# A change to a kernel

A Trainium2 kernel in Tile for eight cores. Each change is traced through the code before it is run; then its result is given, and at the end why.

## The inputs

From the reference program:

~~~python
D_MODEL = 1024
BATCH = 1
SEQ = 256
DEPTH = 2
N_MIXERS = 2
N_MEM = 256
HEAD_DIM = 64
MIX_WIDTH = D_MODEL
MEM_HEADS = 4
MEM_WIDTH = MEM_HEADS * HEAD_DIM
TOK_WIDTH = MIX_WIDTH - MEM_WIDTH
DIFF_HEADS = TOK_WIDTH // (2 * HEAD_DIM)
DIFF_V_DIM = 2 * HEAD_DIM
DIFF_WIDTH = DIFF_HEADS * DIFF_V_DIM
QK_A = DIFF_HEADS * 2 * HEAD_DIM
WIN_Q_HEADS = TOK_WIDTH // HEAD_DIM
WIN_GROUP = 3
WIN_KV_HEADS = WIN_Q_HEADS // WIN_GROUP
WIN_Q_WIDTH = WIN_Q_HEADS * HEAD_DIM
WIN_KV_WIDTH = WIN_KV_HEADS * HEAD_DIM
WIN_WIDTH = WIN_Q_WIDTH
WINDOW = 128
BLOCK = 128
D_FF = 2816
A_IN = 2 * QK_A + DIFF_WIDTH + MEM_WIDTH
B_IN = WIN_Q_WIDTH + 2 * WIN_KV_WIDTH + MEM_WIDTH
N_A = (DEPTH + 1) // 2
N_B = DEPTH // 2
DN_ALPHA = (2 * DEPTH) ** 0.25
DN_BETA = (8 * DEPTH) ** -0.25
LN_EPS = 1e-5
NEG = -1e30
kernel_name = 'hybrid_diffattn_swa_gqa_memory_macaron_deepnorm'
~~~

The reference program's inputs, by name, type and shape, before any split over the cores:

~~~text
x: bfloat16 [1, 256, 1024]
mem: bfloat16 [1, 256, 1024]
ffn1_w13: bfloat16 [2, 1024, 5632]
ffn1_w2: bfloat16 [2, 2816, 1024]
ln1_g: bfloat16 [2, 1024]
ln1_b: bfloat16 [2, 1024]
w_mem_kv: bfloat16 [2, 1024, 512]
w_out: bfloat16 [2, 1024, 1024]
ln2_g: bfloat16 [2, 1024]
ln2_b: bfloat16 [2, 1024]
ffn2_w13: bfloat16 [2, 1024, 5632]
ffn2_w2: bfloat16 [2, 2816, 1024]
ln3_g: bfloat16 [2, 1024]
ln3_b: bfloat16 [2, 1024]
a_w_in: bfloat16 [1, 1024, 2560]
a_lambda_q1: bfloat16 [1, 64]
a_lambda_k1: bfloat16 [1, 64]
a_lambda_q2: bfloat16 [1, 64]
a_lambda_k2: bfloat16 [1, 64]
a_subln_g: bfloat16 [1, 128]
b_w_in: bfloat16 [1, 1024, 1536]
b_sink: bfloat16 [1, 12]
~~~

## The kernel

This version passes the check below.

~~~python
import math
import numpy as np
import ml_dtypes
import concourse.bass as bass
from concourse import mybir
ALU = mybir.AluOpType
AF = mybir.ActivationFunctionType
BF = mybir.dt.bfloat16
F32 = mybir.dt.float32
FR = mybir.dt.float32r
HF = mybir.dt.float16
I32 = mybir.dt.int32
PE = mybir.EngineType.PE
D = 1024
FF = 2816
FS = FF // 8
ALPHA = 4.0 ** 0.25
EPS = 1e-5
EPS_LN = EPS / (ALPHA * ALPHA)
NEG = -1e30
G8 = [list(range(8))]
def input_shard_spec():
    ax = ("core_a", "core_b", "hbm")
    return {"ffn1_w2": (None, ax, None), "ffn2_w2": (None, ax, None), "w_out": (None, ax, None)}
def _slopes(n):
    return 2.0 ** (-8.0 * np.arange(1, n + 1) / n)
def _const_table():
    t = np.zeros((8, 128, 8), np.float32)
    sa, sb = _slopes(6), _slopes(12)
    for c in range(8):
        unit = c < 6
        t[c, :, 0] = 1.0 if unit else 0.0
        t[c, :, 1] = 0.0 if unit else 1.0
        t[c, :, 2] = -8.0 * sa[c] if unit else 0.0
        t[c, :, 3] = -8.0 * sb[2 * c] if unit else 0.0
        t[c, :, 4] = -8.0 * sb[2 * c + 1] if unit else 0.0
        t[c, :, 5] = NEG if unit else 0.0
        t[c, :, 6] = EPS if unit else 1.0
    return t
def kernel(tc, ins, outs):
    nc = tc.nc
    ve, sc, gp, sy = nc.vector, nc.scalar, nc.gpsimd, nc.sync
    last = {}
    class pe:
        @staticmethod
        def matmul(*a, **k):
            last["pe"] = nc.tensor.matmul(*a, **k)
        @staticmethod
        def transpose(*a, **k):
            last["pe"] = nc.tensor.transpose(*a, **k)
    pid = nc.partition_id()
    is_mem = (pid + 2) // 8
    ctab = nc.inline_tensor(_const_table(), name="core_table")
    ident_d = nc.inline_tensor(np.eye(128).astype(ml_dtypes.bfloat16), name="ident_tab")
    from contextlib import ExitStack
    sc.preload_act_table_set("exp_and_others")
    es = ExitStack()
    with es:
        wp = es.enter_context(tc.sbuf_pool(name="w", bufs=1))
        wk = es.enter_context(tc.sbuf_pool(name="wk", bufs=2))
        pp = es.enter_context(tc.psum_pool(name="pp", bufs=1))
        def T(shape, dt, name):
            return wp.tile(shape, dt, name=name)
        es.enter_context(tc.manual_schedule())
        def dep(ins_, key):
            tc.add_manual_dep(ins_.ins, last[key].ins.name, mybir.DependencyInfo(mybir.DependencyClass.Sync, mybir.DependencyReason.DATA), reason="pace")
        x_nat = wp.tile([128, 2, D], BF, name="x_nat", tag="nat", bufs=1)
        sy.dma_start(out=x_nat[:, 0, :], in_=ins["x"][0, 0:128, :])
        ident = T([128, 128], BF, "ident")
        sc.dma_start(out=ident[:], in_=ident_d[:, :])
        cst = T([128, 8], F32, "cst")
        rows = T([128, 128], BF, "rows")
        lamv = T([128, 4, 64], BF, "lamv")
        sinkt = T([128, 16], BF, "sinkt")
        w13 = {}
        w2 = {}
        def load_ffn(l, n, kp):
            src = ins[f"ffn{n}_w13"]
            t = wp.tile([128, 8, 768], BF, name=f"w13_{l}{n}", tag="w13", bufs=3)
            gp.memset(t[:, :, 352:384], 0.0)
            gp.memset(t[:, :, 736:768], 0.0)
            w13[l, n] = t
            u = wp.tile([128, 3, D], BF, name=f"w2_{l}{n}", tag="w2", bufs=3)
            w2[l, n] = u
            for k0 in range(0, 8, kp):
                for j in range(2):
                    s = src[l, 128 * k0:128 * (k0 + kp), bass.ds(pid * FS + j * FF, FS)]
                    yield sy.dma_start(out=t[:, k0:k0 + kp, 384 * j:384 * j + FS], in_=s.rearrange("(k p) f -> p k f", p=128))
            s = ins[f"ffn{n}_w2"]
            yield sy.dma_start(out=u[:, 0:2, :], in_=s[l, 0:256, :].rearrange("(k p) d -> p k d", p=128))
            yield sy.dma_start(out=u[0:96, 2, :], in_=s[l, 256:352, :])
        def cols(src2d, off, n, out):
            return sy.dma_start(out=out, in_=src2d[:, bass.ds(off, n)].rearrange("(k p) f -> p k f", p=128))
        for _ in load_ffn(0, 1, 2):
            pass
        sy.dma_start(out=x_nat[:, 1, :], in_=ins["x"][0, 128:256, :])
        gb_names = ["ln1_g", "ln2_g", "ln3_g", "ln1_b", "ln2_b", "ln3_b"]
        gp.memset(rows[:], 0.0)
        for i, nm in enumerate(gb_names):
            sy.dma_start(out=rows[16 * i:16 * i + 16, :], in_=ins[nm][:, :].rearrange("l (c p) -> (l c) p", p=128))
        sy.dma_start(out=rows[96:97, :], in_=ins["a_subln_g"][:, :])
        sy.dma_start(out=cst[:], in_=ctab[bass.ds(pid, 1), :, :].rearrange("o p f -> (o p) f"))
        wb, wob = {}, {}
        def load_mix(l):
            par = pid % 2
            src = ins["a_w_in" if l == 0 else "b_w_in"][0]
            q = wp.tile([128, 8, 128], BF, name=f"wq{l}", tag="wq", bufs=2)
            kv = [wp.tile([128, 8, 128], BF, name=f"w{c}{l}", tag=f"w{c}", bufs=2) for c in "kv"]
            wob[l] = wp.tile([128, D], BF, name=f"wob{l}", tag="wob", bufs=2)
            wb[l] = (q, *kv)
            offs = (pid * 128 + 768, pid * 128 + 1536) if l == 0 else ((pid // 3) * 128 + 768, (pid // 3) * 128 + 1024)
            with tc.If(pid < 6) as br:
                for t, o in zip(kv, offs):
                    cols(src, o, 128, t[:])
            with br.Else():
                for t, o in zip(kv, (par * 128, par * 128 + 256)):
                    cols(ins["w_mem_kv"][l], o, 128, t[:])
            yield None
            yield cols(src, pid * 128 + is_mem * (1536 if l == 0 else 512), 128, q[:])
            yield sy.dma_start(out=wob[l][:], in_=ins["w_out"][l, :, :])
        def conv_mix(l):
            a = [pid % 3 // 2, ((pid + pid // 6) % 3 + 1) // 2]
            q, *kv = wb[l]
            ts = [q]
            for t in kv:
                n = wp.tile([128, 8, 128], BF, name="wx", bufs=2)
                for s in range(2):
                    gp.tensor_copy(n[:, :, 64 * s:64 * s + 64], t[:, :, bass.ds(a[s] * 64, 64)])
                ts.append(n)
            wb[l] = ts
        mem_nat = T([128, 2, D], BF, "mem_nat")
        for h in range(2):
            sy.dma_start(out=mem_nat[:, h, :], in_=ins["mem"][0, 128 * h:128 * h + 128, :])
        for _ in load_mix(0):
            pass
        for i, nm in enumerate(["a_lambda_q1", "a_lambda_k1", "a_lambda_q2", "a_lambda_k2"]):
            sy.dma_start(out=lamv[:, i, :], in_=ins[nm][0:1, :].broadcast_to([128, 64]))
        gp.memset(sinkt[:], NEG)
        sy.dma_start(out=sinkt[:, 0:12], in_=ins["b_sink"][0:1, :].broadcast_to([128, 12]))
        def later():
            yield from load_ffn(0, 2, 4)
            yield from load_ffn(1, 1, 4)
            yield from load_mix(1)
            yield from load_ffn(1, 2, 4)
        later_it = later()
        def bulk(n):
            for _ in range(n):
                d = next(later_it, 0)
                if d not in (0, None) and "pe" in last:
                    dep(d, "pe")
        identh = T([128, 128], HF, "identh")
        onef = T([128, 128], F32, "onef")
        ones = T([128, 128], FR, "ones")
        ones128 = T([128, 128], FR, "ones128")
        dist = T([128, 2, 256], F32, "dist")
        biasA = T([128, 2, 256], F32, "biasA")
        biasB = [T([128, 2, 256], F32, f"biasB{s}") for s in range(2)]
        def consts1():
            gp.memset(onef[:], 1.0)
            gp.tensor_copy(identh[:], ident[:])
            ve.tensor_scalar(ones[:], onef[:], 1.0 / 1024.0, None, ALU.mult)
            ve.tensor_scalar(ones128[:], onef[:], 1.0 / 128.0, None, ALU.mult)
            gp.iota(dist[:], pattern=[[128, 2], [-1, 256]], base=0, channel_multiplier=1, allow_small_or_imprecise_dtypes=True)
            ve.scalar_tensor_tensor(dist[:], dist[:], -1.0, dist[:], ALU.mult, ALU.max)
            for l in range(2):
                for b in range(2):
                    gp.memset(vm[l, b][:], 0.0)
                    gp.tensor_copy(v01[l, b][:], vm[l, b][:])
        def consts2():
            ve.tensor_scalar(biasA[:], dist[:], cst[:, 2:3], None, ALU.mult)
        def consts3():
            maskw = wk.tile([128, 2, 256], F32, name="maskw", tag="Sb", bufs=2)
            ve.tensor_scalar(maskw[:], dist[:], 128.5, cst[:, 5:6], ALU.is_gt, ALU.mult)
            for s in range(2):
                ve.scalar_tensor_tensor(biasB[s][:], dist[:], cst[:, 3 + s:4 + s], maskw[:], ALU.mult, ALU.add)
        def PS(shape, dt, tag, bufs):
            return pp.tile(shape, dt, name=tag, tag=tag, bufs=bufs)
        xT0 = [T([128, 8, 128], BF, f"xT{h}") for h in range(2)]
        xor_cur = [T([128, 16, 8], BF, f"xo_i{h}") for h in range(2)]
        def x_T(h):
            ps = PS([128, 8, 128], BF, "y", 2)
            for k in range(8):
                pe.transpose(ps[:, k, :], x_nat[:, h, 128 * k:128 * k + 128], ident[:])
            (ve.tensor_copy if h == 0 else sc.copy)(xT0[h][:], ps[:])
            ve.tensor_copy(xor_cur[h][:].rearrange("p t m -> p m t"), xT0[h][:, :, bass.ds(pid * 16, 16)])
            yield
        gb = T([128, 97], F32, "gb")
        def prep_gb():
            gbps = PS([128, 97], BF, "m", 1)
            pe.transpose(gbps[:], rows[0:97, :], ident[0:97, 0:97])
            ve.tensor_copy(gb[:], gbps[:])
        def g_of(n, l):
            return gb[:, (n - 1) * 16 + l * 8:(n - 1) * 16 + l * 8 + 8]
        def b_of(n, l):
            return gb[:, 48 + (n - 1) * 16 + l * 8:48 + (n - 1) * 16 + l * 8 + 8]
        gA = T([128, 1], F32, "gA")
        nls = T([128, 1], F32, "nls")
        nsink = T([128, 2], F32, "nsink")
        psink = T([128, 2], F32, "psink")
        memT = T([128, 8, 256], BF, "memT")
        def prep_small():
            lam_init = 0.8 - 0.6 * math.exp(0.0)
            ve.tensor_scalar(gA[:], gb[:, 96:97], 1.0 - lam_init, None, ALU.mult)
            ve.tensor_scalar(gA[:], gA[:], cst[:, 0:1], cst[:, 1:2], ALU.mult, ALU.add)
            lp = T([128, 2, 64], F32, "lp")
            lsum = T([128, 2], F32, "lsum")
            lamt = T([128, 1], F32, "lamt")
            for i in range(2):
                ve.tensor_tensor(lp[:, i, :], lamv[:, 2 * i, :], lamv[:, 2 * i + 1, :], ALU.mult)
            ve.tensor_reduce(lsum[:], lp[:], mybir.AxisListType.X, ALU.add)
            lex = T([128, 2], F32, "lex")
            sc.activation(lex[:], lsum[:], AF.Exp)
            ve.tensor_tensor(lamt[:], lex[:, 1:2], lex[:, 0:1], ALU.subtract)
            ve.tensor_scalar(lamt[:], lamt[:], lam_init, None, ALU.subtract)
            ve.tensor_tensor(nls[:], lamt[:], cst[:, 0:1], ALU.mult)
            ve.tensor_copy(psink[:], sinkt[:, bass.ds(pid * 2, 2)])
            ve.tensor_scalar(nsink[:], psink[:], -1.0, None, ALU.mult)
        def prep_mem():
            for h in range(2):
                ps = PS([128, 8, 128], BF, "y", 2)
                for k in range(8):
                    pe.transpose(ps[:, k, :], mem_nat[:, h, 128 * k:128 * k + 128], ident[:])
                sc.copy(memT[:, :, 128 * h:128 * h + 128], ps[:])
                yield
        km, vm, v01 = {}, {}, {}
        for l in range(2):
            for b in range(2):
                vm[l, b] = T([128, 2, 128], F32, f"vm{l}{b}")
                v01[l, b] = T([128, 2, 128], FR, f"v01_{l}{b}")
        def mem_kv(l):
            ps = PS([128, 256], F32, "gu", 3)
            for k in range(8):
                pe.matmul(ps[:], wb[l][1][:, k, :], memT[:, k, :], start=k == 0, stop=k == 7)
            km[l] = T([128, 256], F32, f"km{l}")
            sc.activation(km[l][:], ps[:], AF.Copy, scale=cst[:, 1:2])
            for b in range(2):
                ps = PS([128, 128], F32, "gu", 3)
                for k in range(8):
                    pe.matmul(ps[:], memT[:, k, 128 * b:128 * b + 128], wb[l][2][:, k, :], start=k == 0, stop=k == 7)
                t = vm[l, b]
                ve.tensor_scalar(t[:, 0, 0:64], ps[:, 0:64], cst[:, 1:2], None, ALU.mult)
                ve.tensor_scalar(t[:, 1, 64:128], ps[:, 64:128], cst[:, 1:2], None, ALU.mult)
        NST = 6
        rz, xg = {}, {}
        for i in range(3):
            for h in range(2):
                rz[i, h] = rz[i + 3, h] = T([128, 8, 16, 8], BF, f"rz{i}{h}")
                xg[i, h] = xg[i + 3, h] = T([128, 8, 16, 8], HF, f"xg{i}{h}")
        ofin = [T([16, D], BF, f"ofin{h}") for h in range(2)]
        og = [T([128, D], BF, f"og{h}") for h in range(2)]
        shared = [t[:] for t in (*[rz[i, h] for i in range(3) for h in range(2)], *[xg[i, h] for i in range(3) for h in range(2)], *og)]
        cc = es.enter_context(tc.collective(replica_groups=G8, shared_outs=shared, sems=24))
        sem_next = iter(range(24))
        def a2a(dst, src):
            s = cc.sems[next(sem_next)]
            inc = cc.remote_dma_broadcast_einops(dst[:].rearrange("p r t m -> p r (t m)"), src[:].rearrange("p r t m -> p r (t m)"), remote_sem=s, rearrange="R p S f -> S p R f")
            cc.wait_inc(s, inc, acquire=[dst[:]])
        def ag(dst, src):
            s = cc.sems[next(sem_next)]
            inc = cc.remote_dma_broadcast_einops(dst[:].rearrange("p r t m -> p r (t m)"), src[:].rearrange("p t m -> p (t m)"), remote_sem=s, repeat="R p f -> S p R f")
            cc.wait_inc(s, inc, acquire=[dst[:]])
        def xmov(i):
            if i < 0:
                return lambda h, k: xT0[h][:, k, :]
            return lambda h, k: xg[i, h][:].rearrange("p r t m -> p (r t) m")[:, :, k]
        def evac_y(i, h, ps2, scale):
            stg = wk.tile([128, 8, 16, 8], BF, name="stg")
            for j in range(2):
                dst = stg[:].rearrange("p r t m -> p m (r t)")[:, 4 * j:4 * j + 4, :]
                if j == 1:
                    sc.activation(dst, ps2[j][:], AF.Copy, scale=scale)
                else:
                    ve.tensor_scalar(dst, ps2[j][:], scale, None, ALU.mult)
            a2a(rz[i, h], stg)
        def ffn(i, l, n, h, kouter=False):
            mov = xmov(i - 1)
            W, U = w13[l, n], w2[l, n]
            hT = wk.tile([128, 3, 128], BF, name="hT")
            gus = [PS([128, 2, 128], F32, "gu", 3) for f in range(3)]
            def elem(f):
                e = wk.tile([128, 128], F32, name="e", bufs=4)
                sc.activation(e[:], gus[f][:, 0, :], AF.Tanh, scale=0.5)
                ve.scalar_tensor_tensor(e[:], e[:], 1.0, gus[f][:, 0, :], ALU.add, ALU.mult)
                ve.tensor_tensor(hT[:, f, :], e[:], gus[f][:, 1, :], ALU.mult)
            if kouter:
                for k in range(8):
                    for f in range(3):
                        for j in range(2):
                            pe.matmul(gus[f][:, j, :], W[:, k, 384 * j + 128 * f:384 * j + 128 * f + 128], mov(h, k), start=k == 0 and j == 0, stop=k == 7 and j == 1)
                for f in range(3):
                    elem(f)
                    yield
            else:
                for f in range(3):
                    for j in range(2):
                        for k in range(8):
                            pe.matmul(gus[f][:, j, :], W[:, k, 384 * j + 128 * f:384 * j + 128 * f + 128], mov(h, k), start=k == 0, stop=k == 7)
                    elem(f)
                    yield
            ys = [PS([128, 4, 128], F32, "y", 2) for _ in range(2)]
            for f in range(3):
                r = 128 if f < 2 else 96
                for m in range(8):
                    pe.matmul(ys[m // 4][:, m % 4, :], U[0:r, f, 128 * m:128 * m + 128], hT[0:r, f, :], start=f == 0 and m % 4 == 0, stop=f == 2 and m % 4 == 3)
                if f == 1:
                    yield
            evac_y(i, h, ys, 0.25 / ALPHA)
            yield
        def ln(i, l, n, h):
            z = PS([128, 128], F32, "z", 2)
            for s in range(8):
                pe.matmul(z[:], ident[:], rz[i, h][:, s, :, :].rearrange("p t m -> p (t m)"), start=s == 0, stop=False)
            pe.matmul(z[:], ident[:], xor_cur[h][:].rearrange("p t m -> p (t m)"), start=False, stop=True)
            zz = wk.tile([128, 2, 16, 8], FR, name="zz")
            z3 = z[:].rearrange("p (t m) -> p t m", m=8)
            sc.activation(zz[:, 1], z3, AF.Square)
            sc.copy(zz[:, 0], z3)
            yield
            st = PS([128, 2, 16, 8], F32, "z", 2)
            pe.matmul(st[:].rearrange("p a t m -> p (a t m)"), ones[:], zz[:].rearrange("p a t m -> p (a t m)"), start=True, stop=True)
            mv = wk.tile([128, 2, 16], F32, name="mv")
            ve.tensor_reduce(mv[:], st[:], mybir.AxisListType.X, ALU.add)
            mean = mv[:, 0, :]
            rstd = wk.tile([128, 16], F32, name="rstd")
            y2 = wk.tile([128, 16], F32, name="y2")
            var = wk.tile([128, 16], F32, name="var")
            c = wk.tile([128, 16, 8], F32, name="cz")
            ve.tensor_tensor(y2[:], mean, mean, ALU.mult)
            ve.scalar_tensor_tensor(var[:], mv[:, 1, :], EPS_LN, y2[:], ALU.add, ALU.subtract)
            ve.tensor_scalar(rstd[:].bitcast(I32), var[:].bitcast(I32), -0.5, float(0x5F3759DF), ALU.mult, ALU.add)
            ve.tensor_tensor(c[:], z3, mean.unsqueeze(2).broadcast_to([128, 16, 8]), ALU.subtract)
            ve.tensor_tensor(y2[:], rstd[:], rstd[:], ALU.mult)
            ve.scalar_tensor_tensor(y2[:], y2[:], -0.5, var[:], ALU.mult, ALU.mult)
            ve.scalar_tensor_tensor(rstd[:], y2[:], 1.5, rstd[:], ALU.add, ALU.mult)
            ve.tensor_tensor(c[:], c[:], g_of(n, l).unsqueeze(1).broadcast_to([128, 16, 8]), ALU.mult)
            ve.tensor_tensor(y2[:], rstd[:], rstd[:], ALU.mult)
            ve.tensor_tensor(c[:], c[:], rstd[:].unsqueeze(2).broadcast_to([128, 16, 8]), ALU.mult)
            ve.scalar_tensor_tensor(y2[:], y2[:], -0.5, var[:], ALU.mult, ALU.mult)
            ve.scalar_tensor_tensor(c[:], y2[:].unsqueeze(2).broadcast_to([128, 16, 8]), 1.5, c[:], ALU.add, ALU.mult)
            bb = b_of(n, l).unsqueeze(1).broadcast_to([128, 16, 8])
            xb = T([128, 16, 8], HF, f"xb{i}{h}")
            ve.tensor_tensor(xb[:], c[:], bb, ALU.add)
            if i < NST - 1:
                ag(xg[i, h], xb)
            xor_cur[h] = xb
            yield
        qT = {l: T([128, 256], FR, f"qT{l}") for l in range(2)}
        kT = {l: T([128, 256], FR, f"kT{l}") for l in range(2)}
        def proj(i, l, h):
            mov = xmov(i - 1)
            hs = slice(128 * h, 128 * h + 128)
            for j, dst in ((1, kT[l]), (0, qT[l])):
                ps = PS([128, 128], F32, "gu", 3)
                for k in range(8):
                    pe.matmul(ps[:], wb[l][j][:, k, :], mov(h, k), start=k == 0, stop=k == 7)
                if j == 0:
                    sc.copy(dst[:, hs], ps[:])
                else:
                    ve.scalar_tensor_tensor(dst[:, hs], ps[:], cst[:, 0:1], km[l][:, hs], ALU.mult, ALU.add)
                yield
            ps = PS([128, 128], F32, "gu", 3)
            for k in range(8):
                pe.matmul(ps[:], mov(h, k), wb[l][2][:, k, :], start=k == 0, stop=k == 7)
            v = v01[l, h]
            if l == 0:
                ve.scalar_tensor_tensor(v[:, 0, :], ps[:], cst[:, 0:1], vm[l, h][:, 0, :], ALU.mult, ALU.add)
                ve.scalar_tensor_tensor(v[:, 1, :], ps[:], nls[:, 0:1], vm[l, h][:, 1, :], ALU.mult, ALU.add)
            else:
                for s in range(2):
                    cs = slice(64 * s, 64 * s + 64)
                    ve.scalar_tensor_tensor(v[:, s, cs], ps[:, cs], cst[:, 0:1], vm[l, h][:, s, cs], ALU.mult, ALU.add)
            yield
        def attn(i, l, h):
            hs = slice(128 * h, 128 * h + 128)
            nm = wk.tile([128, 2], F32, name="nm")
            sm = wk.tile([128, 2], F32, name="sm")
            P = wk.tile([128, 2, 256], HF, name="P")
            Sb = wk.tile([128, 2, 256], F32, name="Sb", tag="Sb", bufs=2)
            for s in range(2):
                ss = slice(64 * s, 64 * s + 64)
                S = PS([128, 256], F32, "gu", 3)
                pe.matmul(S[:], qT[l][ss, hs], kT[l][ss, :], start=True, stop=True)
                bias = biasA[:, h, :] if l == 0 else biasB[s][:, h, :]
                init = 3e38 if l == 0 else nsink[:, s:s + 1]
                ve.tensor_tensor_reduce(Sb[:, s, :], S[:], bias, -0.125, init, ALU.add, ALU.min, nm[:, s:s + 1])
                sc.activation(P[:, s, :], Sb[:, s, :], AF.Exp, bias=nm[:, s:s + 1], scale=-1.0, accum_out=sm[:, s:s + 1])
            if l == 1:
                sk = wk.tile([128, 2], F32, name="sk")
                for s in range(2):
                    sc.activation(sk[:, s:s + 1], psink[:, s:s + 1], AF.Exp, bias=nm[:, s:s + 1])
                ve.tensor_tensor(sm[:], sm[:], sk[:], ALU.add)
            rc = wk.tile([128, 2], F32, name="rc")
            ve.reciprocal(rc[:], sm[:])
            dg = wk.tile([128, 2, 128], HF, name="dg")
            for s in range(2):
                ve.tensor_scalar(dg[:, s, :], ident[:], rc[:, s:s + 1], None, ALU.mult)
            yield
            PTs = wk.tile([128, 2, 2, 128], FR, name="PTs")
            for s in range(2):
                PT = PS([128, 2, 128], F32, "gu", 3)
                for kb in range(2):
                    pe.matmul(PT[:, kb, :], P[:, s, 128 * kb:128 * kb + 128], dg[:, s, :], start=True, stop=True)
                (ve.tensor_copy if s == 0 else sc.copy)(PTs[:, s], PT[:])
            yield
            oT = PS([128, 128], F32, "z", 2)
            for s in range(2):
                for kb in range(2):
                    pe.matmul(oT[:], v01[l, kb][:, s, :], PTs[:, s, kb, :], start=s + kb == 0, stop=s + kb == 2)
            of = wk.tile([128, 128], HF, name="of")
            if l == 0:
                sq = wk.tile([128, 128], FR, name="sq")
                sc.activation(sq[:], oT[:], AF.Square)
                ms = PS([128, 128], F32, "m", 1)
                pe.matmul(ms[:], ones128[:], sq[:], start=True, stop=True)
                rr = wk.tile([128, 128], F32, name="rr")
                sc.activation(rr[:], ms[:], AF.Ln, scale=cst[:, 0:1], bias=cst[:, 6:7])
                sc.activation(rr[:], rr[:], AF.Exp, scale=-0.5)
                ve.scalar_tensor_tensor(of[:], oT[:], gA[:, 0:1], rr[:], ALU.mult, ALU.mult)
            else:
                ve.tensor_copy(of[:], oT[:])
            yield
            ys = [PS([128, 4, 128], F32, "y", 2) for _ in range(2)]
            for m in range(8):
                pe.matmul(ys[m // 4][:, m % 4, :], wob[l][:, 128 * m:128 * m + 128], of[:], start=True, stop=True)
            evac_y(i, h, ys, 1.0 / ALPHA)
            yield
        def final(h):
            ps = PS([16, 8, 128], HF, "y", 2)
            for m in range(8):
                pe.transpose(ps[:, m, :], xor_cur[h][:, :, m], identh[:])
            (ve.tensor_copy if h == 0 else sc.copy)(ofin[h][:].rearrange("p (m d) -> p m d", d=128), ps[:])
            s = cc.sems[next(sem_next)]
            inc = cc.remote_dma_broadcast_einops(og[h][:], ofin[h][:], remote_sem=s, repeat="R p f -> S (R p) f")
            cc.wait_inc(s, inc, acquire=[og[h][:]])
            sy.dma_start(out=outs[0][0, 128 * h:128 * h + 128, :], in_=og[h][:])
        def go(g, n=99, b=0):
            for _ in range(n):
                if next(g, 0) == 0:
                    break
            bulk(b)
        go(x_T(0))
        fa = ffn(0, 0, 1, 0, kouter=True)
        go(fa, 3)
        go(x_T(1))
        consts1()
        go(fa)
        fb = ffn(0, 0, 1, 1)
        prep_gb()
        consts2()
        for l in range(2):
            i = 3 * l
            la = ln(i, l, 1, 0)
            lb = ln(i, l, 1, 1)
            go(fb, 3)
            if l == 0:
                pm = prep_mem()
                go(pm, 1)
                go(la, 1, 1)
                go(fb, 1)
                go(la, 1, 1)
                go(fb, 1)
                go(pm, 1)
                mem_kv(l)
                prep_small()
            else:
                go(la, 1)
                go(fb, 1)
                go(la, 1)
                go(fb, 1)
                consts3()
                mem_kv(l)
            go(lb, 1, 2)
            pa, pb = proj(i + 1, l, 0), proj(i + 1, l, 1)
            go(pa, 1, 1)
            go(lb, 1)
            go(pa, 2, 1)
            if l == 0:
                sc.preload_act_table_set("natural_log_exp_and_others")
            aa, ab = attn(i + 1, l, 0), attn(i + 1, l, 1)
            go(pb, 1, 1)
            go(aa, 1)
            go(pb, 1, 1)
            go(ab, 1)
            go(pb, 1)
            go(aa, 1, 1)
            go(ab, 1, 1)
            go(aa, 1)
            go(ab, 1, 1)
            go(aa, 1)
            go(ab, 1, 1)
            if l == 0:
                sc.preload_act_table_set("exp_and_others")
            la, lb = ln(i + 1, l, 2, 0), ln(i + 1, l, 2, 1)
            fa, fb = ffn(i + 2, l, 2, 0), ffn(i + 2, l, 2, 1)
            go(la, 1)
            go(la, 1, 1)
            go(lb, 1)
            go(lb, 1)
            go(fa, 3, 2)
            go(fa, 2, 1)
            la = ln(i + 2, l, 3, 0)
            go(fb, 3, 2)
            go(la, 1)
            go(fb, 1, 1)
            go(la, 1)
            if l == 0:
                conv_mix(1)
            go(fb, 1)
            lb = ln(i + 2, l, 3, 1)
            if l == 0:
                fa, fb = ffn(i + 3, 1, 1, 0), ffn(i + 3, 1, 1, 1)
                go(fa, 1)
                go(lb, 1)
                go(fa, 1)
                go(lb, 1)
                go(fa)
            else:
                final(0)
                go(lb)
                final(1)
~~~

## The check

Each version is built for the chip and then run in the instruction-level simulator with its race detector on. The run must end, and the outputs must be finite and agree with the reference within bounds. A version can fail by a data race, a semaphore race, a deadlock, NaN or inf, wrong values, a read of memory that it has not written, or a refusal by the build. The simulator fills memory that was never written with NaN and refuses most reads of bytes that still belong to an earlier tile. Tile gives a tile its slot at its first write; tiles of one tag take their slots in the order in which the code first writes them, while other ready work may be reordered; a deadlock over slots is found when the kernel is built. The race detector takes semaphore waits and drains, with what follows from them, as order. Queue order serves between TensorE's matmuls and transposes, except in the row-tile case below; on another engine it does not order a compute instruction's write after an earlier compute instruction's read, whatever the distance. It also counts as data races, when nothing orders them, two engines on one PSUM bank and 32-partition quadrant, reads included; two matmuls from different row tiles of one tiling mode into one bank and quadrant; and two Pool instructions in which different Q7 cores both read or both write the same 16 partitions, the cores being counted from each operand's start partition. A wait on an engine's compute instruction covers its earlier compute instructions. Most reads of SBUF or PSUM bytes last written under another tensor's name are refused, padding included.

## Change 1, to the kernel above

~~~diff
--- before.py
+++ after.py
@@ -18,6 +18,7 @@
 EPS = 1e-5
 EPS_LN = EPS / (ALPHA * ALPHA)
 NEG = -1e30
+RS = (1.87661680, -1.25213725, 0.375520646)
 G8 = [list(range(8))]
 def input_shard_spec():
     ax = ("core_a", "core_b", "hbm")
@@ -91,9 +92,12 @@
             yield sy.dma_start(out=u[0:96, 2, :], in_=s[l, 256:352, :])
         def cols(src2d, off, n, out):
             return sy.dma_start(out=out, in_=src2d[:, bass.ds(off, n)].rearrange("(k p) f -> p k f", p=128))
-        for _ in load_ffn(0, 1, 2):
+        ffn0_loads = load_ffn(0, 1, 2)
+        for _ in range(8):
+            next(ffn0_loads)
+        sy.dma_start(out=x_nat[:, 1, :], in_=ins["x"][0, 128:256, :])
+        for _ in ffn0_loads:
             pass
-        sy.dma_start(out=x_nat[:, 1, :], in_=ins["x"][0, 128:256, :])
         gb_names = ["ln1_g", "ln2_g", "ln3_g", "ln1_b", "ln2_b", "ln3_b"]
         gp.memset(rows[:], 0.0)
         for i, nm in enumerate(gb_names):
@@ -109,6 +113,7 @@
             wob[l] = wp.tile([128, D], BF, name=f"wob{l}", tag="wob", bufs=2)
             wb[l] = (q, *kv)
             offs = (pid * 128 + 768, pid * 128 + 1536) if l == 0 else ((pid // 3) * 128 + 768, (pid // 3) * 128 + 1024)
+            yield cols(src, pid * 128 + is_mem * (1536 if l == 0 else 512), 128, q[:])
             with tc.If(pid < 6) as br:
                 for t, o in zip(kv, offs):
                     cols(src, o, 128, t[:])
@@ -116,7 +121,6 @@
                 for t, o in zip(kv, (par * 128, par * 128 + 256)):
                     cols(ins["w_mem_kv"][l], o, 128, t[:])
             yield None
-            yield cols(src, pid * 128 + is_mem * (1536 if l == 0 else 512), 128, q[:])
             yield sy.dma_start(out=wob[l][:], in_=ins["w_out"][l, :, :])
         def conv_mix(l):
             a = [pid % 3 // 2, ((pid + pid // 6) % 3 + 1) // 2]
@@ -131,13 +135,12 @@
         mem_nat = T([128, 2, D], BF, "mem_nat")
         for h in range(2):
             sy.dma_start(out=mem_nat[:, h, :], in_=ins["mem"][0, 128 * h:128 * h + 128, :])
-        for _ in load_mix(0):
-            pass
         for i, nm in enumerate(["a_lambda_q1", "a_lambda_k1", "a_lambda_q2", "a_lambda_k2"]):
             sy.dma_start(out=lamv[:, i, :], in_=ins[nm][0:1, :].broadcast_to([128, 64]))
         gp.memset(sinkt[:], NEG)
         sy.dma_start(out=sinkt[:, 0:12], in_=ins["b_sink"][0:1, :].broadcast_to([128, 12]))
         def later():
+            yield from load_mix(0)
             yield from load_ffn(0, 2, 4)
             yield from load_ffn(1, 1, 4)
             yield from load_mix(1)
@@ -177,6 +180,12 @@
             return pp.tile(shape, dt, name=tag, tag=tag, bufs=bufs)
         xT0 = [T([128, 8, 128], BF, f"xT{h}") for h in range(2)]
         xor_cur = [T([128, 16, 8], BF, f"xo_i{h}") for h in range(2)]
+        wz = T([128, 512], BF, "wz")
+        ve.memset(wz[:], 0.0)
+        def fill(n):
+            ps = PS([128, 512], F32, "m", 1)
+            for _ in range(n):
+                nc.tensor.matmul(ps[:], wz[:, 0:128], wz[:], start=True, stop=True)
         def x_T(h):
             ps = PS([128, 8, 128], BF, "y", 2)
             for k in range(8):
@@ -217,7 +226,7 @@
             ve.tensor_scalar(nsink[:], psink[:], -1.0, None, ALU.mult)
         def prep_mem():
             for h in range(2):
-                ps = PS([128, 8, 128], BF, "y", 2)
+                ps = PS([128, 8, 128], BF, "m", 1)
                 for k in range(8):
                     pe.transpose(ps[:, k, :], mem_nat[:, h, 128 * k:128 * k + 128], ident[:])
                 sc.copy(memT[:, :, 128 * h:128 * h + 128], ps[:])
@@ -325,18 +334,19 @@
             y2 = wk.tile([128, 16], F32, name="y2")
             var = wk.tile([128, 16], F32, name="var")
             c = wk.tile([128, 16, 8], F32, name="cz")
+            p2 = wk.tile([128, 16], F32, name="p2")
+            bc = lambda t: t.unsqueeze(2).broadcast_to([128, 16, 8])
             ve.tensor_tensor(y2[:], mean, mean, ALU.mult)
+            ve.tensor_tensor(c[:], z3, bc(mean), ALU.subtract)
             ve.scalar_tensor_tensor(var[:], mv[:, 1, :], EPS_LN, y2[:], ALU.add, ALU.subtract)
+            ve.tensor_tensor(c[:], c[:], g_of(n, l).unsqueeze(1).broadcast_to([128, 16, 8]), ALU.mult)
             ve.tensor_scalar(rstd[:].bitcast(I32), var[:].bitcast(I32), -0.5, float(0x5F3759DF), ALU.mult, ALU.add)
-            ve.tensor_tensor(c[:], z3, mean.unsqueeze(2).broadcast_to([128, 16, 8]), ALU.subtract)
             ve.tensor_tensor(y2[:], rstd[:], rstd[:], ALU.mult)
-            ve.scalar_tensor_tensor(y2[:], y2[:], -0.5, var[:], ALU.mult, ALU.mult)
-            ve.scalar_tensor_tensor(rstd[:], y2[:], 1.5, rstd[:], ALU.add, ALU.mult)
-            ve.tensor_tensor(c[:], c[:], g_of(n, l).unsqueeze(1).broadcast_to([128, 16, 8]), ALU.mult)
-            ve.tensor_tensor(y2[:], rstd[:], rstd[:], ALU.mult)
-            ve.tensor_tensor(c[:], c[:], rstd[:].unsqueeze(2).broadcast_to([128, 16, 8]), ALU.mult)
-            ve.scalar_tensor_tensor(y2[:], y2[:], -0.5, var[:], ALU.mult, ALU.mult)
-            ve.scalar_tensor_tensor(c[:], y2[:].unsqueeze(2).broadcast_to([128, 16, 8]), 1.5, c[:], ALU.add, ALU.mult)
+            ve.tensor_tensor(c[:], c[:], bc(rstd[:]), ALU.mult)
+            ve.tensor_tensor(y2[:], y2[:], var[:], ALU.mult)
+            ve.tensor_scalar(p2[:], y2[:], RS[2], RS[1], ALU.mult, ALU.add)
+            ve.tensor_tensor(p2[:], p2[:], y2[:], ALU.mult)
+            ve.scalar_tensor_tensor(c[:], bc(p2[:]), RS[0], c[:], ALU.add, ALU.mult)
             bb = b_of(n, l).unsqueeze(1).broadcast_to([128, 16, 8])
             xb = T([128, 16, 8], HF, f"xb{i}{h}")
             ve.tensor_tensor(xb[:], c[:], bb, ALU.add)
@@ -438,31 +448,33 @@
                 if next(g, 0) == 0:
                     break
             bulk(b)
+        fill(7)
         go(x_T(0))
-        fa = ffn(0, 0, 1, 0, kouter=True)
+        fa, fb = ffn(0, 0, 1, 0, kouter=True), ffn(0, 0, 1, 1)
         go(fa, 3)
         go(x_T(1))
         consts1()
+        go(fb, 2)
         go(fa)
-        fb = ffn(0, 0, 1, 1)
         prep_gb()
-        consts2()
+        bulk(1)
         for l in range(2):
             i = 3 * l
             la = ln(i, l, 1, 0)
             lb = ln(i, l, 1, 1)
-            go(fb, 3)
             if l == 0:
                 pm = prep_mem()
+                go(fb, 2)
+                go(pm, 1)
+                go(fb, 1)
+                go(la, 1, 2)
                 go(pm, 1)
                 go(la, 1, 1)
-                go(fb, 1)
-                go(la, 1, 1)
-                go(fb, 1)
-                go(pm, 1)
+                consts2()
                 mem_kv(l)
                 prep_small()
             else:
+                go(fb, 3)
                 go(la, 1)
                 go(fb, 1)
                 go(la, 1)
@@ -477,17 +489,23 @@
             if l == 0:
                 sc.preload_act_table_set("natural_log_exp_and_others")
             aa, ab = attn(i + 1, l, 0), attn(i + 1, l, 1)
+            fill(4)
             go(pb, 1, 1)
             go(aa, 1)
             go(pb, 1, 1)
             go(ab, 1)
             go(pb, 1)
+            fill(4)
             go(aa, 1, 1)
+            fill(2)
             go(ab, 1, 1)
             go(aa, 1)
+            fill(2)
             go(ab, 1, 1)
+            fill(2)
             go(aa, 1)
             go(ab, 1, 1)
+            fill(6)
             if l == 0:
                 sc.preload_act_table_set("exp_and_others")
             la, lb = ln(i + 1, l, 2, 0), ln(i + 1, l, 2, 1)
~~~

### Trace

1. The diff in order.
 - `RS` adds three constants.
 - The ffn0 loads are split 8 + rest, with the `x_nat[:, 1, :]` DMA between.
 - `load_mix` issues the q load before the `If` and no longer after it.
 - `load_mix(0)` moves from the preamble into `later()`.
 - `wz` (SBUF, 1 KiB per partition) and `fill(n)` (PSUM tag "m") are added.
 - `prep_mem` moves from tag "y" to "m".
 - `ln` gets a new `rstd` polynomial with tile `p2`.
 - The driver moves `fb` earlier, `consts2` later, adds `bulk(1)`, reshuffles `pm`/`la`, and adds `fill` calls around attention.

2. Split load. `load_ffn(0, 1, 2)` has `kp` = 2, so `k0` = 0, 2, 4, 6 with two `j` each: eight yields, then two for w2. Eight `next` calls issue exactly the w13 pieces; the `for` drains the two w2 loads. The first `next` also runs both memsets and sets `w13[0, 1]` and `w2[0, 1]`. All ten are issued before `ffn` names them.

3. Does `load_mix(0)` come early enough? It has three steps: q (which also sets `wb[0]` and `wob[0]`), then the `If` with kv and `yield None`, then wob. Draws before `mem_kv(0)`: `bulk(1)` gives 1, `go(la, 1, 2)` gives 3, `go(la, 1, 1)` gives 4. The kv loads are issued at draw 2, so `wb[0][1]` has a writer before `mem_kv(0)`. q (draw 1) precedes `proj`, wob (draw 3) precedes the last attention stage.

4. Does the shift by three starve a later consumer? The total is 3 + 6 + 6 + 3 + 6 = 24.
 - Draws continue: `go(lb, 1, 2)` 6, `go(pa, 1, 1)` 7, `go(pa, 2, 1)` 8, `go(pb, 1, 1)` 9. ffn(0,2) is complete at 9, before `ffn(2, ...)`.
 - The second pb gives 10, then `aa`, `ab`, `ab`, `ab` with b=1 give 14, and `la` gives 15: ffn(1,1) complete.
 - `go(fa, 3, 2)` gives 17 and `go(fa, 2, 1)` gives 18: `load_mix(1)` complete, with kv at 17, before `conv_mix(1)`.
 - `go(fb, 3, 2)` 20, `go(fb, 1, 1)` 21, then in l = 1 `go(lb, 1, 2)` 23 and `go(pa, 1, 1)` 24: ffn(1,2) complete before `ffn(5, ...)`.
 The fourth w13 tile takes the slot of `w13_01` at draw 19, long after both ffn(0) halves were written into the program. No missing key and no slot cycle.

5. The moved `dep`. The q DMA now gets an edge from `last["pe"]`, an instruction already written (by then `prep_gb`'s transpose). That transpose needs `rows` and `ident`, whose DMAs precede q on the sync queue. No cycle. The kv step yields `None` and gets no edge.

6. `fb` interleaved. Its five yields split 2 + 2 + 1. Tag "gu", three slots: fa's three accumulators are all read by `elem` within `go(fa, 3)`; fb's f = 0 and f = 1 then take freed slots, and nothing else uses "gu" before f = 2. Tag "y": `x_T(0)`, `x_T(1)`, fa's two `ys`, fb's two `ys`, in that order; fa's are released by `evac_y` in `go(fa)`, before fb writes its own. `hT` has two slots for fa and fb; `e` has four, each freed by its own chain. fb reads `xT0[1]`, written by `x_T(1)` before `go(fb, 2)`. Every first write follows the code that frees its slot.

7. Tag "m", one bank. The `fill` tile is [128, 512] F32 = 2048 bytes; `prep_mem`'s is 8·128·2 = 2048 bytes. Banks: 3 + 2 + 2 + 1 = 8, unchanged.
 - `fill(7)` reads `wz`, which `ve.memset` wrote under that name; only TensorE writes the bank, and its writes land in issue order as the Trainium skill's PSUM page states.
 - `prep_gb` and both `prep_mem` halves then take the slot in code order, each freed by a copy.
 - In attention at l = 0, `ms` is written in aa's third stage; the following `fill(2)` waits for `AF.Ln` to read it. Ln needs only `ms`, `cst` and the act queue, so PE resumes; then ab's `ms` waits on fill, which is PE work. No cycle.
 - Does fill's `start=True` clear another group's bits? The same page limits the clearing to the output's bank, and no group is open in "m" then.
 Operands are legal: 128 × 128 stationary, 128 × 512 moving, bf16, fp32 out. No one reads the zeros.

8. `ln`. The seed y0 is as before; u = var·y0². `p2` = (RS[2]·u + RS[1])·u, and the last op gives (p2 + RS[0])·c, where c = (z − mean)·g·y0. At u = 1 the sum is 1.8766168 − 1.25213725 + 0.375520646 = 1.0000002. The coefficients lie near 15/8, −10/8, 3/8, the second-order series. A seed error near 3.4 percent puts u within about 7 percent of 1, so the cubic remainder, 5/16·0.07³, is about 1e-4, below bf16 and fp16 rounding. `g` is applied once, y0 once.

9. `ln` ordering. Could VectorE's read of `z3` meet ScalarE's reads of that bank? It needs `mean`, from `mv`, from `st`, from `zz`, which both ScalarE reads wrote. That chain orders them. `p2` is written before each read; `y2` is rewritten after `var` reads it, and Tile generates those waits. The single PSUM input per instruction is kept.

10. Remaining moves. `consts2` needs `dist` and `cst`, and `biasA` is first read in `attn`. `prep_mem` finishes `memT` (two `go(pm, 1)`) before `mem_kv(0)`. `prep_small` follows `prep_gb`. Collective calls still total 12 + 10 + 2 = 24 against 24 semaphores, in the same order on every core, and the chain protecting reuse of `rz` and `xg` across three stages is untouched.

11. No fault was found. The riskiest new access is `mem_kv(0)` reading weights that now come from the lazy loader; `go(la, 1, 2)`, which reaches draw 3, closes it. The next is the shared "m" bank, closed by the reader of `ms` needing nothing that stands behind the fill. The forecast is a pass.

Verdict before the run: it passes the check (chance of passing: 86 in 100).

### Result

The version passed the check.

## Why change 1 passed

A near version deadlocked:

~~~text
concourse.bass_interp.DeadlockException: Deadlock detected!
Tile y_434 (needed by I-435, InstMatmult from kernel.py::51) is waiting for a slot of tag 'y' (without tag= or offset=, a tile's tag is its name) of pool 'pp' (bufs=2); all of that tag's slots are held by y_416, y_417.
If the tiles on a line above must be live at the same time, raise bufs= for their tag or give some of them another tag.
Core 0, ins I-436, InstMatmult from kernel.py::51 deadlocked waiting for instruction I-435, InstMatmult from kernel.py::51 to start in instruction I-436
[cut]
~~~

From that version to this one:

~~~diff
--- before.py
+++ after.py
@@ -227,5 +227,5 @@
         def prep_mem():
             for h in range(2):
-                ps = PS([128, 8, 128], BF, "y", 2)
+                ps = PS([128, 8, 128], BF, "m", 1)
                 for k in range(8):
                     pe.transpose(ps[:, k, :], mem_nat[:, h, 128 * k:128 * k + 128], ident[:])
~~~

The weak point is the new driver order. `go(fb, 2)` now runs immediately before `go(pm, 1)`. Two of `fb`'s five yields were spent earlier, so this call does the f = 2 `elem` and then writes both `ys` tiles up to `if f == 1: yield`. At that yield both slots of tag "y" are open. Their last matmuls and `evac_y` come only with the following `go(fb, 1)`.

In the near version, `prep_mem` asked for `PS([128, 8, 128], BF, "y", 2)` there. Its first transpose needs a third slot, while the matmuls that would finish `ys` stand behind it in TensorE's order. The message fits: `y_434` waits for a slot of tag 'y', `bufs=2`, held by `y_416` and `y_417` (likely `fb`'s two `ys`); I-436 waits for I-435 to start.

The one differing line, `ps = PS([128, 8, 128], BF, "m", 1)`, takes a different bank. Its earlier users are `fill(7)`, finished by TensorE alone, and `gbps`, freed by the copy into `gb`. Each half is 8·128·2 = 2048 bytes, one bank, freed by `sc.copy` into `memT`.

The old order ran `go(pm, 1)` after `go(fb, 3)`, before any write of `fb`'s `ys` and after `go(fa)` had evacuated `fa`'s. The deciding rule, slots waited for at first write, comes from the check's text and the message.

The trace in hindsight. The forecast was right, but the riskiest place was misnamed. Step 7 shows that "m" is free for `prep_mem`. Step 6 lists the users of "y" correctly, but no step notes that `go(pm, 1)` falls while `fb`'s two `ys` are open, which is why the tag had to move; step 11 ranks the lazy weight loads first.

Step 5 is false in "whose DMAs precede q on the sync queue": the `rows` DMAs are there, but `ident` is loaded by `sc.dma_start`, on the scalar queue. Its conclusion stands, since that load waits for nothing behind q.

The recounted 24 draws, 8 banks, 24 collective calls and polynomial sum of 1.0000002 hold. The pass settles the doubts about slots, loads and order in the simulator; a chip is not run.

To carry over. When generator steps are interleaved anew in a Tile kernel under `tc.manual_schedule()`, list for each pool tag which tiles are still open at every yield, and check that whatever runs there does not need a slot of that tag whose release waits for work that stands later on the same engine.
